# A change to a kernel

A Trainium2 kernel in raw Bass. Each change is traced through the code before it is run; then its result is given, and at the end why.

## The inputs

From the reference program:

~~~python
D_MODEL = 1024
BATCH = 1
SEQ = 256
DEPTH = 2
N_MIXERS = 2
D_FF = 2816
HG_HEADS = 8
HG_KEY = D_MODEL // HG_HEADS
HG_VAL = D_MODEL // HG_HEADS
HG_CHUNK = 64
FOX_HEADS = 16
FOX_HEAD_DIM = D_MODEL // FOX_HEADS
Q_BLOCK = 128
N_HG_LAYERS = (DEPTH + 1) // 2
N_FOX_LAYERS = DEPTH // 2
EPS = 1e-6
MASK_VALUE = -1e30
MIN_GATE = 1e-30
DEPTH_2 = 1
CHUNK = 64
SB_HEADS = 8
SB_HEAD_DIM = 64
SB_WIDTH = SB_HEADS * SB_HEAD_DIM
DA_HEADS = 4
DA_HEAD_DIM = 64
DA_V_DIM = 2 * DA_HEAD_DIM
DA_QK_WIDTH = DA_HEADS * 2 * DA_HEAD_DIM
DA_V_WIDTH = DA_HEADS * DA_V_DIM
N_SUB = 3
NEG = -1e30
IN_SIZES = (SB_WIDTH, SB_WIDTH, SB_WIDTH, DA_QK_WIDTH, DA_QK_WIDTH, DA_V_WIDTH, D_MODEL, D_MODEL)
IN_WIDTH = sum(IN_SIZES)
IN_SPLITS = tuple(int(v) for v in np.cumsum(IN_SIZES)[:-1])
_drawn_inputs = setup_inputs
def setup_inputs(seed=0):
    out = dict(first_inputs(seed))
    for name, value in second_inputs(seed + 1).items():
        if name != "x":
            out[name + "_2"] = value
    return out
def setup_inputs(seed=0):
    import zlib
    import numpy as np
    out = dict(_drawn_inputs(seed))
    spreads = {}
    factors = {'fox_q_norm_g': 7.245,
     'fox_k_norm_g': 8.0,
     'b_ada_2': 4.715,
     'da_lambda_q1_2': 40.574,
     'da_lambda_k1_2': 64.0,
     'da_lambda_q2_2': 2.96,
     'da_subln_2': 12.908}
    for name, (base, spread) in spreads.items():
        noise = np.random.default_rng([zlib.crc32(name.encode()), seed]).standard_normal(out[name].shape)
        drawn = base * np.exp(spread * noise) if base else spread * noise
        out[name] = __import__('jax').numpy.asarray(drawn.astype(out[name].dtype))
    for name, factor in factors.items():
        out[name] = (out[name] * factor).astype(out[name].dtype)
    return out
~~~

## The kernel

This version passes the check below. Parts that the changes do not touch are left out, as marked.

~~~python
import math
from contextlib import ExitStack
import numpy as np
import concourse.bass as bass
import concourse.mybir as mybir
from concourse.alu_op_type import AluOpType as ALU
F32 = mybir.dt.float32
F32R = mybir.dt.float32r
U8 = mybir.dt.uint8
ACT = mybir.ActivationFunctionType
AX_X = mybir.AxisListType.X
P = 128
T = 256
TILES = T // P
D = 1024
KD = D // P
# ... lines 17 to 19 left out
COLS = 512
HALF = D // COLS
SLOT = 4 * COLS
SLOTS = 4
# ... lines 24 to 27 left out
DA_H, DA_D, DA_V = 4, 64, 128
# ... lines 29 to 51 left out
def shape_tables():
# ... lines 53 to 69 left out
    bias = np.zeros((P, DA_H, P + T))
    for h in range(DA_H):
        for first, n, at in ((0, P, 0), (P, T, P)):
# ... lines 73 to 76 left out
    def __init__(self, kind, chunks, filled, seen, name, turned=None, norm=None):
        self.kind, self.chunks, self.filled = kind, chunks, tuple(filled)
        self.ffn, self.kept = seen["ffn"], seen["kept"]
        self.result = seen["result"]
        self.name, self.turned, self.norm = name, turned, norm
def plan():
    filled, stages = [0] * SLOTS, []
    seen = {"ffn": 0, "kept": 0, "result": 0}
    def add(kind, chunks, **more):
# ... lines 86 to 95 left out
        if kind in ("ffn", "out"):
# ... lines 97 to 111 left out
class InOrder:
    def __init__(self, engine, sem):
        self.engine, self.sem, self.n = engine, sem, 0
    def mark(self, instruction):
        self.n += 1
        instruction.then_inc(self.sem, 1)
    def wait(self):
        self.engine.wait_ge(self.sem, self.n)
    def __call__(self, instruction):
        self.mark(instruction)
        self.wait()
def positive(n):
    return not isinstance(n, int) or n > 0
def build(nc, a, out):
# ... lines 126 to 128 left out
    with ctx:
        def sb(name, shape, dtype=F32):
            return ctx.enter_context(nc.sbuf_tensor(name, shape, dtype))
        def sem(name):
            return ctx.enter_context(nc.semaphore(name))
# ... lines 134 to 137 left out
        w_hi = sb("w_hi", [P, SLOTS, SLOT], F32R)
        w_lo = sb("w_lo", [P, SLOTS, SLOT], F32R)
# ... lines 140 to 148 left out
        mod_gate = sb("mod_gate", [P, 3, KD])
        c_silu = sb("c_silu", [P, KD])
        lb = sb("lb", [P, 6, HG_H])
        small = sb("small", [P, 400])
# ... lines 153 to 156 left out
        hT_last_hi = sb("hT_last_hi", [P, 2, P], F32R)
        hT_last_lo = sb("hT_last_lo", [P, 2, P], F32R)
        ps = ctx.enter_context(nc.psum_tensor("ps", [P, 8, COLS], F32))
        C = {n: consts[:, i * P:(i + 1) * P] for i, n in enumerate(CONSTS)}
        causal_wide = consts[:, 7 * P:9 * P]
        ident = C["ident"]
# ... lines 163 to 167 left out
        hg_g_col, q_g_col, k_g_col, subln_col = (cols[:, 112 + i:113 + i] for i in range(4))
        bada_cols = cols[:, ROWS_A:ROWS_A + 72].rearrange("p (i m k) -> p i m k", i=3, m=3)
# ... lines 170 to 176 stand in the diff
        h_ss, h_std, h_rstd = (small[:, 352 + 16 * i:368 + 16 * i] for i in range(3))
        d_max, d_nmax, d_sum, d_rinv = (small[:, 256 + 16 * i:272 + 16 * i].rearrange("p (h n) -> p h n", h=DA_H)
                                        for i in range(4))
        d_ss, d_std, d_rstd = (small[:, 320 + 8 * i:328 + 8 * i] for i in range(3))
        def region(at, *shape):
            n = math.prod(shape)
            r = arena[:, at:at + n]
            if len(shape) == 2:
                return r.rearrange("p (a b) -> p a b", a=shape[0])
            if len(shape) == 3:
                return r.rearrange("p (a b c) -> p a b c", a=shape[0], b=shape[1])
            return r
# ... lines 189 to 195 stand in the diff
        ada_acc = [region(8192 + ADA_FOLD * i, ADA_FOLD) for i in range(2)]
        ada_turned = region(8192 + 2 * ADA_FOLD, ADA_FOLD)
        ada_sel = lb[:, 0:4, :].rearrange("p a b -> p (a b)")
        hg_v, hg_g = region(0, TILES, D), region(2048, TILES, D)
        hg_z, hg_qT, hg_sq = (region(4096, TILES, D) for _ in range(3))
        hg_qrow, hg_o = (region(6144, TILES, D) for _ in range(2))
        hg_tot = region(6144, 2048)
# ... lines 203 to 241 left out
        split_used = [sem(f"split_used{s}") for s in range(SLOTS)]
# ... lines 243 to 252 left out
        x_ready = sem("x_ready")
        squares, stds = sem("squares"), sem("stds")
        src_ready = sem("src_ready")
        turned = sem("turned")
        actT_hi_ready, actT_ready = sem("actT_hi_ready"), sem("actT_ready")
# ... lines 258 to 265 left out
        act_step, dve_step, pool_step = sem("act_step"), sem("dve_step"), sem("pool_step")
        ada_loaded = [sem("ada_loaded0"), sem("ada_loaded1")]
        ada_scaled, ada_by4, ada_by2, ada_summed = (sem(n) for n in ("ada_scaled", "ada_by4", "ada_by2", "ada_summed"))
# ... lines 269 to 274 stand in the diff
        hg_totaled, hg_upd, hg_scored, hg_masked, hg_crossed, hg_copied = (sem(n) for n in (
            "hg_totaled", "hg_upd", "hg_scored", "hg_masked", "hg_crossed", "hg_copied"))
# ... lines 277 to 288 left out
        da_scored, da_max, da_exp, da_p, da_pT, da_pT_ready, da_y = (sem(n) for n in (
            "da_scored", "da_max", "da_exp", "da_p", "da_pT", "da_pT_ready", "da_y"))
# ... lines 291 to 297 stand in the diff
        for layer, i in ((0, 0), (0, 1), (1, 0), (1, 1)):
            w_in = tiled(a["ffn_w_in"][layer, i])
            ffn_w.append((w_in[:, :, 0:F], w_in[:, :, F:2 * F], a["ffn_w_out"][layer, i]))
        for i in (1, 2):
            ffn_w.append((tiled(a[f"ffn{i}_w_gate_2"][0]), tiled(a[f"ffn{i}_w_up_2"][0]), a[f"ffn{i}_w_down_2"][0]))
# ... lines 303 to 307 left out
        def acc(half, t):
            return ps[:, HALF * t + half, :]
# ... lines 310 to 312 left out
        def result_done(engine, st, t):
            if t == 0:
# ... lines 315 to 320 stand in the diff
            return 0, st.filled[0] + c - 1
        following = {id(st): nxt for st, nxt in zip(stages, stages[1:] + [None])}
# ... lines 323 to 326 left out
        def _(sp):
            def free(s, n):
                if positive(n):
                    sp.wait_ge(lo_ready[s], n)
# ... lines 331 to 358 left out
            for st in stages:
# ... lines 360 to 379 left out
                else:
# ... lines 381 to 383 left out
                            proj_pair(st, i)
                    elif st.chunks > 2:
# ... lines 386 to 394 stand in the diff
            nc.gpsimd.memset(eps_col, EPS).then_inc(eps_ready, 1)
            pool.wait_ge(levels_loaded, 16)
# ... lines 397 to 400 left out
            pool.wait_ge(turned, 4 * (by_name["hg_out"].turned + 1))
# ... lines 402 to 404 left out
            def ada_unit(n):
# ... lines 406 to 411 left out
                nc.gpsimd.tensor_tensor(r[:, 0:4, :], r[:, 0:4, :], r[:, 4:8, :], ALU.add).then_inc(ada_by4, 1)
                pool.wait_ge(ada_by4, n + 1)
                nc.gpsimd.tensor_tensor(r[:, 0:2, :], r[:, 0:2, :], r[:, 2:4, :], ALU.add).then_inc(ada_by2, 1)
# ... lines 415 to 417 left out
                nc.gpsimd.tensor_tensor(ada_acc[j % 2][:, at:at + ADA_U], r[:, 0, :], r[:, 1, :], ALU.add).then_inc(ada_summed, 1)
                pool.wait_ge(ada_summed, n + 1)
            half = 3 * ADA_N // 2
            for first in (0, half):
                if first:
                    pool.wait_ge(turned, 4 * (by_name["fox_out"].turned + 1))
# ... lines 424 to 429 stand in the diff
            nc.gpsimd.dma_start(tm_bias.rearrange("p h n -> p (h n)"), a["da_bias"]).then_inc(bias_loaded, 16)
        @block.tensor
        def _(pe):
            def three(to, hi, lo, whi, wlo, start, stop):
                nc.tensor.matmul(to, hi, whi, start=start, stop=False, skip_group_check=True)
                nc.tensor.matmul(to, hi, wlo, start=False, stop=False, skip_group_check=True)
                return nc.tensor.matmul(to, lo, whi, start=False, stop=stop, skip_group_check=True)
            def turn_tile(st, src, t):
                pe.wait_ge(src_ready, 2 * st.turned + t + 1)
                for k in range(KD):
                    last = nc.tensor.transpose(ps[:, 2 * t + k // 4, (k % 4) * P:(k % 4 + 1) * P],
                                               src[:, t, k * P:(k + 1) * P], ident)
                    if k % 4 == 3:
                        last.then_inc(turned, 1)
            def turn_next(st, t):
                nxt = following[id(st)]
                if nxt is not None and nxt.norm is not None:
                    turn_tile(nxt, xn, t)
            def tile_product(st, to, b, t, between=None):
                tok = slice(t * P, (t + 1) * P)
                for k in range(KD):
                    s, w = 2 * b + k // 4, slice((k % 4) * COLS, (k % 4 + 1) * COLS)
                    if k == KD - 2 and between is not None:
                        between()
                    if k % 4 == 0:
                        pe.wait_ge(actT_ready, 4 * st.turned + 2 * t + k // 4 + 1)
                        pe.wait_ge(lo_ready[s], st.filled[s] + 1)
                    last = three(to, actT_hi[:, k, tok], actT_lo[:, k, tok], w_hi[:, s, w], w_lo[:, s, w],
                                 k == 0, k == KD - 1)
                    if k % 4 == 3 and t == TILES - 1:
                        last.then_inc(split_used[s], 1)
                return last
            def rounded_first(st, to, t, between=None):
                tok = slice(t * P, (t + 1) * P)
                for s in range(2):
                    pe.wait_ge(actT_hi_ready, 4 * st.turned + 2 * t + s + 1)
                    pe.wait_ge(lo_ready[s], st.filled[s] + 1)
                    for kk in range(4):
                        k, w = 4 * s + kk, slice(kk * COLS, (kk + 1) * COLS)
                        for half in (w_hi, w_lo):
                            nc.tensor.matmul(to, actT_hi[:, k, tok], half[:, s, w], start=k == 0 and half is w_hi, stop=False,
                                             skip_group_check=True)
                for s in range(2):
                    if s and between is not None:
                        between()
                    pe.wait_ge(actT_ready, 4 * st.turned + 2 * t + s + 1)
                    for kk in range(4):
                        k, w = 4 * s + kk, slice(kk * COLS, (kk + 1) * COLS)
                        last = nc.tensor.matmul(to, actT_lo[:, k, tok], w_hi[:, s, w], start=False, stop=k == KD - 1,
                                                skip_group_check=True)
                    if t == TILES - 1:
# ... lines 481 to 493 stand in the diff
                if st.norm >= 6:
# ... lines 495 to 497 left out
            def ffn(st):
                filled, n = st.filled, st.ffn * NF
                def up(c, s):
# ... lines 501 to 513 left out
                    last.then_inc(split_used[slot], 1)
# ... lines 515 to 527 left out
                def down(c, start):
                    pe.wait_ge(hT_ready, st.ffn * (NF - 1) + c + 1)
# ... lines 530 to 533 left out
                    last.then_inc(split_used[2], 1)
                def down_half(s, f, t, start=False, stop=False, hi=hT_hi, lo=hT_lo, at=0):
                    tok = slice((t - at) * P, (t - at + 1) * P)
                    for half in range(HALF):
                        w = slice(f * D + half * COLS, f * D + (half + 1) * COLS)
                        last = three(acc(half, t), hi[:, f, tok], lo[:, f, tok], w_hi[:, s, w], w_lo[:, s, w], start, stop)
                    return last
# ... lines 541 to 560 left out
                early = nxt is not None and st.result < 6
                pe.wait_ge(hT_ready, (st.ffn + 1) * (NF - 1))
# ... lines 563 to 565 left out
                for t in range(TILES):
                    for f in range(2):
                        last = down_half(2, f, t)
                    if t == 0:
                        turn_hidden_tile(NF - 1, 1)
# ... lines 571 to 583 stand in the diff
                    pe.wait_ge(kept0, st.kept + 2 * i + b - 1)
                    pe.wait_ge(kept1, st.kept + 2 * i + b - 1)
                for s in (2 * b, 2 * b + 1):
                    pe.wait_ge(lo_ready[s], filled[s] + i + 1)
                    for t in range(TILES):
                        tok = slice(t * P, (t + 1) * P)
                        for kk in range(4):
                            k = 4 * (s % 2) + kk
                            w = slice(kk * COLS, (kk + 1) * COLS)
                            last = three(acc(b, t), actT_hi[:, k, tok], actT_lo[:, k, tok],
                                         w_hi[:, s, w], w_lo[:, s, w], k == 0, k == KD - 1)
                        if s % 2 and t == 0:
# ... lines 596 to 602 stand in the diff
                tile_product(st, acc(1, 1), 1, 1)
            def ada_select(piece):
                pe.wait_ge(sel_ready, 1)
                pe.wait_ge(ada_folded, FOLDS // 3 * (piece + 1))
                if piece:
                    pe.wait_ge(mod_ready, piece)
# ... lines 609 to 611 left out
                    last = nc.tensor.matmul(ps[32 * q:32 * q + 32, SMALL_BANK, 0:ADA_N], ada_sel, folded,
                                            start=True, stop=True)
# ... lines 614 to 622 stand in the diff
                    for t in range(TILES):
                        for h in range(HG_H):
                            last = nc.tensor.transpose(ps[:, 4 + 2 * t + h // 4, (h % 4) * P:(h % 4 + 1) * P],
                                                       src[:, t, h * P:(h + 1) * P], ident)
                            if h % 4 == 3:
                                last.then_inc(hg_turned, 1)
                def unit(c, t, between=None):
# ... lines 630 to 632 left out
                    for s in (2 * b, 2 * b + 1):
# ... lines 634 to 640 left out
                        if t:
                            last.then_inc(split_used[s], 1)
# ... lines 643 to 716 left out
            def fox(st):
# ... lines 718 to 724 left out
                def unit(c, t, between=None):
# ... lines 726 to 728 left out
                    for s in (2 * b, 2 * b + 1):
# ... lines 730 to 736 left out
                        if t:
                            last.then_inc(split_used[s], 1)
# ... lines 739 to 752 left out
                def turn(half, banks):
                    for t in range(TILES):
                        pe.wait_ge(fx_normed, 2 * half + t + 1)
                    for n, bank in enumerate(banks):
                        if bank == 5:
                            pe.wait_ge(fx_negc_ready, 3)
                        for kk in range(2):
                            for t in range(TILES):
                                at = COLS * (1 - n // 2) + (2 * (n % 2) + kk) * P
                                last = nc.tensor.transpose(ps[:, bank, kk * T + t * P:kk * T + (t + 1) * P],
                                                           fx_qk[half][:, t, at:at + P], ident)
                        last.then_inc(fx_turned, 1)
                def score(g):
                    first = (4, 1)[g % 2]
# ... lines 767 to 790 left out
                def turn_p(g):
                    first = (4, 1)[g % 2]
# ... lines 793 to 850 left out
            def token_mixer(st):
# ... lines 852 to 867 left out
                def turn(at, first):
                    for k in range(4):
                        for t in range(TILES):
                            last = nc.tensor.transpose(ps[:, first + k // 2, (k % 2) * T + t * P:(k % 2) * T + (t + 1) * P],
                                                       tm_p[:, t, at + k * P:at + (k + 1) * P], ident)
                    last.then_inc(tm_turned, 1)
# ... lines 874 to 951 left out
                def branch_unit(n, half, t, between=None):
# ... lines 953 to 969 left out
                    if t:
                        last.then_inc(split_used[s], 1)
# ... lines 972 to 985 left out
                pe.wait_ge(mod_ready, 3)
# ... lines 987 to 1039 left out
            nc.tensor.transpose(ps[:, SMALL_BANK, 0:48], rows_a[0:48, :], ident[0:48, 0:48]).then_inc(cols_turned, 1)
            def turn_vectors():
                pe.wait_ge(rows_loaded, 16 * 11)
                nc.tensor.transpose(ps[:, HT_BANK, 0:ROWS_A], rows_a[0:ROWS_A, :], ident[0:ROWS_A, 0:ROWS_A])
                nc.tensor.transpose(ps[:, HT_BANK, P:P + 72], rows_b[0:72, :], ident[0:72, 0:72]).then_inc(cols_turned, 1)
# ... lines 1045 to 1058 left out
        def _(act):
            step = InOrder(act, act_step)
            def split_hi(s, n):
                act.wait_ge(raw_loaded[s], 32 * (n + 1))
                if positive(n):
                    act.wait_ge(split_used[s], n)
                nc.scalar.copy(w_hi[:, s, :], raw[:, s, :]).then_inc(hi_ready[s], 1)
            def turn(st, b):
                act.wait_ge(turned, 4 * st.turned + b + 1)
                src, ks, tok = turned_bank(b)
                if st.name == "hg_out":
                    last = nc.scalar.activation(actT_hi[:, ks, tok], src, ACT.Copy, scale=hg_g_col)
                elif st.norm is None:
                    last = nc.scalar.copy(actT_hi[:, ks, tok], src)
                else:
                    for kk in range(4):
                        k = ks.start + kk
                        if st.norm < 6:
                            last = nc.scalar.activation(actT_hi[:, k, tok], src[:, kk, :], ACT.Copy,
                                                        scale=norm_cols[:, st.norm * KD + k:st.norm * KD + k + 1])
                        else:
                            i = st.norm - 6
                            if b == kk == 0:
                                act.wait_ge(mod_ready, i + 1)
                            last = nc.scalar.activation(actT_hi[:, k, tok], src[:, kk, :], ACT.Identity,
                                                        bias=modc[:, i, 0, k:k + 1], scale=mod_scale[:, i, k:k + 1])
                last.then_inc(actT_hi_ready, 1)
            def norm(st, t):
                n = st.norm
                if n:
                    act.wait_ge(x_ready, 2 * (n - 1) + t + 1)
                else:
                    act.wait_ge(x_loaded[t], 16)
                nc.scalar.activation(junk[:, t, :], x[:, t, :], ACT.Square, accum_out=n_ss[:, t:t + 1]).then_inc(squares, 1)
                act.wait_ge(squares, 2 * n + t + 1)
                nc.scalar.activation(n_std[:, t:t + 1], n_ss[:, t:t + 1], ACT.Sqrt, bias=eps_col, scale=1.0 / D).then_inc(stds, 1)
            def post(st, t):
# ... lines 1096 to 1106 stand in the diff
            def second_chunk(st):
                if st.kind == "ffn":
                    split_hi(3, st.filled[3])
            def after_ffn(st, nxt):
                post(st, 0)
                if nxt is None:
# ... lines 1113 to 1133 left out
            def wide(st):
                if st.norm >= 6:
                    act.wait_ge(gate_wide, st.norm - 6 + 1)
                    nc.scalar.copy(gate_row.rearrange("p (h n) -> p h n", h=HALF), ps[:, HT_BANK:HT_BANK + 2, :])\
                        .then_inc(gate_row_ready, 1)
            def ffn(st):
                filled, n = st.filled, st.ffn * NF
                def turned_hi(c):
                    act.wait_ge(hT_turned, st.ffn * (NF + 1) + c + 1)
                    nc.scalar.copy(hT_hi[:, :, :], ps[:, HT_BANK, :].rearrange("p (f t) -> p f t", f=2)).then_inc(hT_hi_ready, 1)
                def silu(c, between=None):
# ... lines 1145 to 1148 left out
                    act.wait_ge(split_used[1], filled[1] + c + 1)
# ... lines 1150 to 1166 left out
                def last_hi(t):
                    act.wait_ge(hT_turned, st.ffn * (NF + 1) + NF + t)
                    if t:
                        act.wait_ge(result0_done, st.result + 1)
# ... lines 1171 to 1177 left out
            def hgrn(st):
# ... lines 1179 to 1181 left out
                def keep(c):
                    act.wait_ge(proj0_done, st.kept + c + 1)
                    nc.scalar.copy(hg_kept(c, 0), acc(c % 2, 0) if c else ps[:, UP_BANK, :]).then_inc(kept0, 1)
                def gate(c, t):
# ... lines 1186 to 1188 left out
                    else:
                        act.wait_ge(split_used[2 * b + 1], st.filled[2 * b + 1] + st.chunks // 2)
                    nc.scalar.activation(hg_g[:, t, b * COLS:(b + 1) * COLS], acc(b, t), ACT.Silu).then_inc(hg_gate, 1)
# ... lines 1192 to 1199 left out
                for b in range(4):
# ... lines 1201 to 1203 left out
                    nc.scalar.activation(hg_kT[:, t, at], ps[:, 4 + b, :], ACT.Sigmoid, scale=-1.0).then_inc(hg_k, 1)
# ... lines 1205 to 1218 left out
                for t in range(TILES):
                    act.wait_ge(hg_out, t + 1)
                    nc.scalar.activation(hg_sq[:, t, :].rearrange("p (h n) -> p h n", h=2),
                                         ps[:, 4 + 2 * t:6 + 2 * t, :], ACT.Square).then_inc(hg_squared, 1)
                load_sqrt()
                for t in range(TILES):
                    act.wait_ge(hg_mean, t + 1)
                    n = slice(t * HG_H, (t + 1) * HG_H)
                    nc.scalar.activation(h_std[:, n], h_ss[:, n], ACT.Sqrt, bias=eps_col, scale=1.0 / P).then_inc(hg_std, 1)
# ... lines 1228 to 1235 left out
            def fox(st):
# ... lines 1237 to 1246 left out
                def gate(c, t):
# ... lines 1248 to 1250 left out
                    else:
                        act.wait_ge(split_used[2 * b + 1], st.filled[2 * b + 1] + st.chunks // 2)
# ... lines 1253 to 1272 left out
                def exps(g):
                    s = fx_s[g % 2]
                    act.wait_ge(fx_max, g + 1)
                    for i in range(8):
# ... lines 1277 to 1279 left out
                        nc.scalar.activation(s[:, at], s[:, at], ACT.Exp, bias=f_nmax[:, n:n + 1],
                                             accum_out=f_sum[:, n:n + 1]).then_inc(fx_exp, 1)
# ... lines 1282 to 1328 left out
            def token_mixer(st):
# ... lines 1330 to 1349 left out
                def sb_weights(j):
                    w = sb_e[j % 2]
                    diag = w.rearrange("p h (b n) -> p h b n", n=P)[:, :, 0::2, :]
# ... lines 1353 to 1368 left out
                def da_weights(h):
                    p = da_probs[h % 2]
                    act.wait_ge(da_max, h + 1)
                    for qb, at in ((0, slice(0, P)), (1, slice(P, P + T))):
                        for sub in range(2):
                            i = 2 * qb + sub
                            nc.scalar.activation(p[:, sub, at], p[:, sub, at], ACT.Exp, bias=d_nmax[:, h, i:i + 1],
                                                 accum_out=d_sum[:, h, i:i + 1]).then_inc(da_exp, 1)
# ... lines 1377 to 1435 left out
                for t in range(TILES):
                    nc.scalar.activation(yd_sqs[:, t, :], ps[:, 4 + t, :], ACT.Square).then_inc(yd_sq, 1)
                split_hi(2, mix.filled[2])
                act.wait_ge(yd_mean, 1)
                nc.scalar.activation(d_std, d_ss, ACT.Sqrt, bias=eps_col, scale=1.0 / DA_V).then_inc(yd_std, 1)
# ... lines 1441 to 1443 left out
                for b in range(2):
                    nc.scalar.activation(actT_hi[:, 4 + 2 * b:6 + 2 * b, :], ps[:, b, :].rearrange("p (k t) -> p k t", k=2),
                                         ACT.Copy, scale=subln_s_col).then_inc(yd_hi, 1)
# ... lines 1447 to 1463 left out
            nc.scalar.dma_start(ident, a["consts"][:, 0:P]).then_inc(ident_loaded, 16)
# ... lines 1465 to 1484 left out
            nc.scalar.dma_start(zf_raw[:, :, :], tiled(a["fox_w_in"][0])[:, :, 4 * D:FOX_IN]).then_inc(zf_loaded, 16)
# ... lines 1486 to 1502 left out
        def _(dve):
# ... lines 1504 to 1508 left out
            def turn(st, b):
                dve.wait_ge(actT_hi_ready, 4 * st.turned + b + 1)
                src, ks, tok = turned_bank(b)
                lo, hi = actT_lo[:, ks, tok], actT_hi[:, ks, tok].bitcast(F32)
                if st.name == "hg_out":
                    last = nc.vector.scalar_tensor_tensor(lo, src, hg_g_col, hi, ALU.mult, ALU.subtract)
                elif st.norm is None:
                    last = nc.vector.tensor_tensor(lo, src, hi, ALU.subtract)
                elif st.norm < 6:
                    for kk in range(4):
                        k = ks.start + kk
                        last = nc.vector.scalar_tensor_tensor(lo[:, kk, :], src[:, kk, :],
                                                              norm_cols[:, st.norm * KD + k:st.norm * KD + k + 1],
                                                              hi[:, kk, :], ALU.mult, ALU.subtract)
                else:
                    i = st.norm - 6
                    if b >= 2:
                        dve.wait_ge(actT_ready, 4 * st.turned + b - 1)
                    whole = modulated[:, b % 2, :].rearrange("p (k t) -> p k t", k=4)
                    for kk in range(4):
                        k = ks.start + kk
                        step.mark(nc.vector.tensor_scalar(whole[:, kk, :], src[:, kk, :], mod_scale[:, i, k:k + 1],
                                                          modc[:, i, 0, k:k + 1], ALU.mult, ALU.add))
                    step.wait()
                    last = nc.vector.tensor_tensor(lo, whole, hi, ALU.subtract)
                last.then_inc(actT_ready, 1)
            def norm(st, t):
# ... lines 1536 to 1549 stand in the diff
                                             ps[:, SMALL_BANK, 0:ADA_N].rearrange("p (m k) -> p m k", m=3),
                                             bada_cols[:, piece, :, :], ALU.add))
                step(nc.vector.scalar_tensor_tensor(mod_scale[:, piece, :], modc[:, piece, 1, :], 1.0,
                                                    pre_cols[:, piece, :], ALU.add, ALU.mult))
                nc.vector.scalar_tensor_tensor(mod_gate[:, piece, :], modc[:, piece, 2, :], RESID[piece],
                                               post_cols[:, piece, :], ALU.mult, ALU.mult).then_inc(mod_ready, 1)
            def residual(st, t):
                if st.result < 6:
                    result_done(dve, st, t)
                    for half in range(HALF):
                        at = x[:, t, half * COLS:(half + 1) * COLS]
                        last = nc.vector.scalar_tensor_tensor(at, acc(half, t), 1.0 if st.kind == "out" else 0.5, at,
                                                              ALU.mult, ALU.add)
                        if half == 0:
                            step.mark(last)
# ... lines 1565 to 1578 stand in the diff
            def after_ffn(st, nxt):
                if st.result < 6:
# ... lines 1581 to 1585 left out
                if nxt is None:
                    residual(st, 1)
                    return
# ... lines 1589 to 1600 stand in the diff
                norm(nxt, 0)
                split_lo(0, nxt.filled[0])
                turn(nxt, 0)
                split_lo(1, nxt.filled[1])
                if st is not None:
                    residual(st, 1)
                turn(nxt, 1)
                norm(nxt, 1)
# ... lines 1609 to 1615 stand in the diff
                    dve.wait_ge(hT_hi_ready, st.ffn * (NF - 1) + c + 1)
                    nc.vector.tensor_tensor(hT_lo[:, :, :], ps[:, HT_BANK, :].rearrange("p (f t) -> p f t", f=2),
# ... lines 1618 to 1642 left out
                if st.norm in (5, 6):
                    modulation(st.norm - 5)
# ... lines 1645 to 1650 stand in the diff
                    with dve.Fori(1, NF - 1) as c:
                        middle(c)
# ... lines 1653 to 1661 left out
            def last_lo(st, t):
                dve.wait_ge(hT_last_rounded, 2 * st.ffn + t + 1)
                nc.vector.tensor_tensor(hT_last_lo[:, :, :], ps[:, HT_BANK + t, 0:2 * P].rearrange("p (f t) -> p f t", f=2),
                                        hT_last_hi[:, :, :].bitcast(F32), ALU.subtract).then_inc(hT_last_ready, 1)
            def hgrn(st):
# ... lines 1667 to 1669 left out
                def keep(c):
                    s = 2 * (c % 2) + 1
                    dve.wait_ge(split_used[s], st.filled[s] + c // 2 + 1)
                    nc.vector.tensor_copy(hg_kept(c, 1), acc(c % 2, 1) if c else ps[:, UP_BANK + 1, :]).then_inc(kept1, 1)
                def spread(v, h):
                    return v.unsqueeze(2).to_broadcast([P, D // (2 * h), h])
                def update(n):
                    h, last_level = LEVELS[n], n == len(LEVELS) - 1
                    for t in range(TILES):
# ... lines 1679 to 1683 left out
                        if not last_level or t == 1:
                            nc.vector.tensor_tensor(q, q, spread(tot[:, :, 0], h), ALU.mult).then_inc(hg_upd, 1)
                        if not last_level or t == 0:
                            nc.vector.tensor_tensor(k, k, spread(tot[:, :, 1], h), ALU.mult).then_inc(hg_upd, 1)
                        if not last_level:
                            to = hg_totals(t, 2 * h).rearrange("p n two -> p (n two)")
                            nc.vector.tensor_tensor(to, tot[:, :, 0], tot[:, :, 1], ALU.mult).then_inc(hg_totaled, 1)
# ... lines 1691 to 1724 left out
                step.wait()
# ... lines 1726 to 1730 left out
                for t in range(TILES):
                    nc.vector.tensor_tensor(hg_Q[:, t, :], hg_qT[:, t, :], hg_f[:, t, :], ALU.mult).then_inc(hg_qf, 1)
# ... lines 1733 to 1757 left out
                for t in range(TILES):
                    dve.wait_ge(hg_squared, t + 1)
                    n = slice(t * HG_H, (t + 1) * HG_H)
                    nc.vector.tensor_reduce(h_ss[:, n], hg_sq[:, t, :].rearrange("p (g n) -> p g n", n=P),
                                            AX_X, ALU.add).then_inc(hg_mean, 1)
                for t in range(TILES):
# ... lines 1764 to 1774 left out
                    step.wait()
# ... lines 1776 to 1783 left out
            def fox(st):
# ... lines 1785 to 1787 left out
                def keep(c):
                    s = 2 * (c % 2) + 1
                    dve.wait_ge(split_used[s], st.filled[s] + c // 2 + 1)
# ... lines 1791 to 1795 left out
                def mean(half):
                    for t in range(TILES):
                        dve.wait_ge(fx_squared, 2 * half + t + 1)
                        at = 32 * half + 16 * t
                        nc.vector.tensor_reduce(f_ss[:, at:at + 16], fx_sq[:, t, :].rearrange("p (g n) -> p g n", n=FOX_D),
                                                AX_X, ALU.add).then_inc(fx_mean, 1)
# ... lines 1802 to 1833 left out
                def masked_max(g):
                    s, first = fx_s[g % 2], (4, 1)[g % 2]
# ... lines 1836 to 1851 left out
                def turned_p(g):
                    dve.wait_ge(fx_pT, g + 1)
                    first = (4, 1)[g % 2]
# ... lines 1855 to 1909 left out
                step.wait()
# ... lines 1911 to 1916 left out
                step.wait()
# ... lines 1918 to 1926 left out
            def token_mixer(st):
# ... lines 1928 to 1932 left out
                def keep(c):
                    s = 2 * (c % 2) + 1
                    dve.wait_ge(split_used[s], st.filled[s] + c // 2 + 1)
# ... lines 1936 to 1957 left out
                def biased_max(h):
# ... lines 1959 to 1967 left out
                    step.wait()
                    nc.vector.tensor_scalar(d_nmax[:, h, :], d_max[:, h, :], -1.0, None, ALU.mult).then_inc(da_max, 1)
                def difference(h):
# ... lines 1971 to 1977 left out
                    step.wait()
                    for qb, at in blocks:
                        nc.vector.scalar_tensor_tensor(p[:, 0, at], p[:, 1, at], d_rinv[:, h, 2 * qb + 1:2 * qb + 2], p[:, 0, at],
                                                       ALU.mult, ALU.add).then_inc(da_p, 1)
# ... lines 1982 to 1986 left out
                def gated(n, half, t):
                    at = half * COLS
                    dve.wait_ge(tm_gates, 2 * n + t + 1)
                    if t:
                        dve.wait_ge(split_used[2 * n + half], mix.filled[2 * n + half] + 1)
# ... lines 1992 to 1994 left out
                    nc.vector.tensor_tensor(g, g, ps[:, 6 + half, :], ALU.mult).then_inc(branch_gated, 1)
                    if n:
# ... lines 1997 to 1999 left out
                        if half:
                            step.wait()
# ... lines 2002 to 2008 left out
                nc.vector.tensor_scalar(neg_lam_col, ps[:, 5, 0:1], -1.0, None, ALU.mult).then_inc(lam_ready, 1)
# ... lines 2010 to 2045 left out
                split_lo(0, mix.filled[0])
                split_lo(1, mix.filled[1])
# ... lines 2048 to 2053 stand in the diff
                dve.wait_ge(yd_std, 1)
                step(nc.vector.reciprocal(d_rstd, d_std))
                for t in range(TILES):
                    nc.vector.tensor_tensor(tm_yd[:, t, :].rearrange("p (h n) -> p h n", h=DA_H),
                                            ps[:, 4 + t, :].rearrange("p (h n) -> p h n", h=DA_H),
                                            d_rstd[:, 4 * t:4 * t + 4].unsqueeze(2).to_broadcast([P, DA_H, DA_V]), ALU.mult)\
# ... lines 2060 to 2082 left out
            def vectors():
# ... lines 2084 to 2086 left out
                step.wait()
# ... lines 2088 to 2096 left out
                nc.vector.tensor_reduce(ada_sel, ident.rearrange("p (q c) -> p c q", q=4), AX_X, ALU.add).then_inc(sel_ready, 1)
# ... lines 2098 to 2105 left out
                nc.vector.scalar_tensor_tensor(lam_one_col, lam_exps[:, 0:1], LAMBDA_INIT, lam_exps[:, 1:2],
                                               ALU.add, ALU.subtract).then_inc(lam_one, 1)
# ... lines 2108 to 2140 left out
~~~

## The check

Each version is built for the chip and then run in the instruction-level simulator with its race detector on. The run must end, and the outputs must be finite and agree with the reference within bounds. A version can fail by a data race, a semaphore race, a deadlock, NaN or inf, wrong values, a read of memory that it has not written, or a refusal by the build. The simulator fills memory that was never written with NaN and refuses most reads of bytes that still belong to an earlier tile. The race detector takes semaphore waits and drains, with what follows from them, as order. Queue order serves between TensorE's matmuls and transposes, except in the row-tile case below; on another engine it does not order a compute instruction's write after an earlier compute instruction's read, whatever the distance. It also counts as data races, when nothing orders them, two engines on one PSUM bank and 32-partition quadrant, reads included; two matmuls from different row tiles of one tiling mode into one bank and quadrant; and two Pool instructions in which different Q7 cores both read or both write the same 16 partitions, the cores being counted from each operand's start partition. A wait on an engine's compute instruction covers its earlier compute instructions. Most reads of SBUF or PSUM bytes last written under another tensor's name are refused, padding included.

## Change 1, to the kernel above

~~~diff
--- before.py
+++ after.py
@@ -170,7 +170,7 @@
         n_ss, n_std, n_rstd = small[:, 0:4], small[:, 4:8], small[:, 8:12]
         eps_col = small[:, 12:13]
         lam_col, neg_lam_col, q_g8_col, subln_s_col = (small[:, 13 + i:14 + i] for i in range(4))
-        sqrt_col = small[:, 17:18]
+        sqrt_col, p_ss, p_bias = small[:, 17:18], small[:, 18:20], small[:, 20:22]
         f_ss, f_std, f_rstd = small[:, 32:96], small[:, 96:160], small[:, 160:224]
         f_nmax, f_sum, f_rinv, f_max = (small[:, 256 + 32 * i:288 + 32 * i] for i in range(4))
         f_pick = small[:, 384:384 + FOX_H]
@@ -189,7 +189,8 @@
         xn = region(0, TILES, D)
         junk = region(2048, TILES, D)
         gate_diag = region(4096, KD, P)
-        modulated = region(4096, 2, 4 * P)
+        last_diag = region(14336, KD, P)
+        modulated = region(7168, 2, 4 * P)
         gate_row = region(16384, D)
         rows_a, rows_b = region(8704, P), region(8832, P)
         ada_raw = region(5120, 2, KD, ADA_U)
@@ -269,6 +270,7 @@
         ada_block, ada_folded, sel_ready = sem("ada_block"), sem("ada_folded"), sem("sel_ready")
         ada_reduced, mod_ready = sem("ada_reduced"), sem("mod_ready")
         diag_ready, gate_wide, gate_row_ready = sem("diag_ready"), sem("gate_wide"), sem("gate_row_ready")
+        post_half, post_sum = sem("post_half"), sem("post_sum")
         post_sq, post_std, sqrt_loaded = sem("post_sq"), sem("post_std"), sem("sqrt_loaded")
         hg_turned, hg_q, hg_sig, hg_k = sem("hg_turned"), sem("hg_q"), sem("hg_sig"), sem("hg_k")
         hg_kT_ready, hg_qf, hg_zeroed = (sem(n) for n in ("hg_kT_ready", "hg_qf", "hg_zeroed"))
@@ -291,7 +293,7 @@
         yd_sq, yd_mean, yd_std, yd_normed, yd_turned, yd_hi, yd_ready, tm_gates = (sem(n) for n in (
             "yd_sq", "yd_mean", "yd_std", "yd_normed", "yd_turned", "yd_hi", "yd_ready", "tm_gates"))
         branch_gated, branch_half = sem("branch_gated"), sem("branch_half")
-        stored = sem("stored")
+        stored, x_half = sem("stored"), sem("x_half")
         def tiled(w):
             return w.rearrange("(k p) n -> p k n", p=P)
         ffn_w = []
@@ -315,6 +317,13 @@
                 engine.wait_ge(result0_done, st.result + 1)
             else:
                 engine.wait_ge(split_used[3], st.filled[3] + (2 if st.kind == "ffn" else 1))
+        def half_done(engine, st, t):
+            if st.kind == "ffn":
+                engine.wait_ge(post_half, (1 if st.result == 6 else 4) + t)
+            elif t == 0:
+                engine.wait_ge(post_half, 3)
+            else:
+                engine.wait_ge(split_used[1], st.filled[1] + 1)
         def first_slot(st, c):
             if isinstance(c, int) and c < 2:
                 return ((0, st.filled[0]), (3, st.filled[3]))[c]
@@ -386,9 +395,14 @@
                         with sp.Fori(1, st.chunks // 2) as i:
                             proj_pair(st, i)
             for t in range(TILES):
-                sp.wait_ge(x_ready, 2 * 8 + t + 1)
-                nc.sync.dma_start(out[0, t * P:(t + 1) * P, :], x[:, t, :]).then_inc(stored, 16)
-            sp.wait_ge(stored, 32)
+                for half in range(HALF):
+                    at = slice(half * COLS, (half + 1) * COLS)
+                    if half:
+                        sp.wait_ge(x_ready, 2 * 8 + t + 1)
+                    else:
+                        sp.wait_ge(x_half, t + 1)
+                    nc.sync.dma_start(out[0, t * P:(t + 1) * P, at], x[:, t, at]).then_inc(stored, 16)
+            sp.wait_ge(stored, 64)
         @block.gpsimd
         def _(pool):
             step = InOrder(pool, pool_step)
@@ -424,6 +438,8 @@
                 ada_load(first)
                 ada_load(first + 1)
                 for n in range(first, first + half):
+                    if n == first + half // 2:
+                        pool.wait_ge(actT_ready, 4 * ((8 if first else 4) + 1))
                     ada_unit(n)
                     if n + 2 < first + half:
                         ada_load(n + 2)
@@ -481,13 +497,15 @@
                         last.then_inc(split_used[s], 1)
                 return last
             def first_chunk(st, banks, tile0_done):
-                rounded_first(st, banks[0], 0, lambda: turn_tile(st, xn, 1)).then_inc(tile0_done, 1)
+                def between():
+                    turn_tile(st, xn, 1)
+                    if st.kind == "ffn" and st.norm >= 6:
+                        gate_wide_row(st.norm - 6)
+                rounded_first(st, banks[0], 0, between).then_inc(tile0_done, 1)
                 rounded_first(st, banks[1], 1)
             def after_first_chunk(st):
                 if st.norm == 0:
                     turn_vectors()
-                if st.norm >= 6:
-                    gate_wide_row(st.norm - 6)
                 if st.norm == 5:
                     ada_select(0)
             def after_second_chunk(st):
@@ -571,13 +589,24 @@
                     else:
                         last.then_inc(split_used[2], 1)
                     pe.wait_ge(hT_last_ready, 2 * st.ffn + t + 1)
-                    for f in range(2):
-                        if f and t and early:
-                            turn_next(st, 0)
-                        last = down_half(3, f, t, stop=f == 1, hi=hT_last_hi, lo=hT_last_lo, at=t)
+                    if early:
+                        for f in range(2):
+                            if f and t:
+                                turn_next(st, 0)
+                            last = down_half(3, f, t, stop=f == 1, hi=hT_last_hi, lo=hT_last_lo, at=t)
+                    else:
+                        for half in range(HALF):
+                            for f in range(2):
+                                w = slice(f * D + half * COLS, f * D + (half + 1) * COLS)
+                                last = three(acc(half, t), hT_last_hi[:, f, :], hT_last_lo[:, f, :],
+                                             w_hi[:, 3, w], w_lo[:, 3, w], False, f == 1)
+                            if half == 0:
+                                last.then_inc(post_half, 1)
                     last.then_inc(split_used[3] if t else result0_done, 1)
                 if not early:
                     turn_next(st, 0)
+                    if nxt is not None:
+                        gate_wide_row(nxt.norm - 6)
             def chunk(st, i, b):
                 filled = st.filled
                 if not (isinstance(i, int) and i == 0):
@@ -596,7 +625,9 @@
                             last.then_inc(proj0_done, 1)
                     last.then_inc(split_used[s], 1)
             def out_proj(st, src):
-                tile_product(st, acc(0, 0), 0, 0, lambda: turn_tile(st, src, 1))
+                last = tile_product(st, acc(0, 0), 0, 0, lambda: turn_tile(st, src, 1))
+                if st.result >= 6:
+                    last.then_inc(post_half, 1)
                 tile_product(st, acc(1, 0), 1, 0).then_inc(result0_done, 1)
                 tile_product(st, acc(0, 1), 0, 1)
                 turn_next(st, 0)
@@ -614,9 +645,10 @@
                 last.then_inc(ada_reduced, 1)
             def gate_wide_row(i):
                 pe.wait_ge(diag_ready, i + 1)
+                diag = last_diag if i == 2 else gate_diag
                 for k in range(KD):
                     last = nc.tensor.matmul(ps[:, HT_BANK + k // 4, (k % 4) * P:(k % 4 + 1) * P], C["ones"],
-                                            gate_diag[:, k, :], start=True, stop=True)
+                                            diag[:, k, :], start=True, stop=True)
                 last.then_inc(gate_wide, 1)
             def hgrn(st):
                 def turn(src, kind):
@@ -1096,11 +1128,16 @@
                 i = st.result - 6
                 if i < 0:
                     return
+                half_done(act, st, t)
+                nc.scalar.activation(junk[:, t, 0:COLS], acc(0, t), ACT.Square, accum_out=p_ss[:, t:t + 1]).then_inc(post_sum, 1)
+                act.wait_ge(post_sum, 4 * i + 2 * t + 1)
+                nc.scalar.activation(p_bias[:, t:t + 1], p_ss[:, t:t + 1], ACT.Identity, bias=eps_col, scale=1.0 / D)\
+                    .then_inc(post_sum, 1)
                 result_done(act, st, t)
-                nc.scalar.activation(junk[:, t, :].rearrange("p (h n) -> p h n", h=HALF), ps[:, HALF * t:HALF * t + HALF, :],
-                                     ACT.Square, accum_out=n_ss[:, 2 + t:3 + t]).then_inc(post_sq, 1)
+                nc.scalar.activation(junk[:, t, COLS:D], acc(1, t), ACT.Square, accum_out=n_ss[:, 2 + t:3 + t]).then_inc(post_sq, 1)
                 act.wait_ge(post_sq, 2 * i + t + 1)
-                nc.scalar.activation(n_std[:, 2 + t:3 + t], n_ss[:, 2 + t:3 + t], ACT.Sqrt, bias=eps_col, scale=1.0 / D)\
+                act.wait_ge(post_sum, 4 * i + 2 * t + 2)
+                nc.scalar.activation(n_std[:, 2 + t:3 + t], n_ss[:, 2 + t:3 + t], ACT.Sqrt, bias=p_bias[:, t:t + 1], scale=1.0 / D)\
                     .then_inc(post_std, 1)
             def load_sqrt():
                 nc.scalar.activation(sqrt_col, eps_col, ACT.Sqrt).then_inc(sqrt_loaded, 1)
@@ -1536,14 +1573,13 @@
                 dve.wait_ge(stds, 2 * st.norm + t + 1)
                 step(nc.vector.reciprocal(n_rstd[:, t:t + 1], n_std[:, t:t + 1]))
                 nc.vector.tensor_scalar(xn[:, t, :], x[:, t, :], n_rstd[:, t:t + 1], None, ALU.mult).then_inc(src_ready, 1)
-            def diagonal_gate(st):
-                if st.norm >= 6:
-                    i = st.norm - 6
-                    dve.wait_ge(mod_ready, i + 1)
-                    dve.wait_ge(actT_ready, 4 * st.turned + 4)
-                    nc.vector.tensor_tensor(gate_diag, ident.unsqueeze(1).to_broadcast([P, KD, P]),
-                                            mod_gate[:, i, :].unsqueeze(2).to_broadcast([P, KD, P]), ALU.mult)\
-                        .then_inc(diag_ready, 1)
+            def diagonal_gate(i):
+                dve.wait_ge(mod_ready, i + 1)
+                if i:
+                    dve.wait_ge(gate_wide, i)
+                nc.vector.tensor_tensor(last_diag if i == 2 else gate_diag, ident.unsqueeze(1).to_broadcast([P, KD, P]),
+                                        mod_gate[:, i, :].unsqueeze(2).to_broadcast([P, KD, P]), ALU.mult)\
+                    .then_inc(diag_ready, 1)
             def modulation(piece):
                 dve.wait_ge(ada_reduced, piece + 1)
                 step(nc.vector.tensor_tensor(modc[:, piece, :, :],
@@ -1565,14 +1601,23 @@
                     step.wait()
                     last.then_inc(x_ready, 1)
                 else:
+                    for half in range(HALF):
+                        at = slice(half * COLS, (half + 1) * COLS)
+                        if half:
+                            dve.wait_ge(post_sq, 2 * (st.result - 6) + t + 1)
+                        else:
+                            dve.wait_ge(post_sum, 4 * (st.result - 6) + 2 * t + 1)
+                        step.mark(nc.vector.tensor_tensor(xn[:, t, at], acc(half, t), gate_row[:, at], ALU.mult))
                     dve.wait_ge(post_std, 2 * (st.result - 6) + t + 1)
                     step(nc.vector.reciprocal(n_rstd[:, 2 + t:3 + t], n_std[:, 2 + t:3 + t]))
-                    for half in range(HALF):
-                        at = slice(half * COLS, (half + 1) * COLS)
-                        step.mark(nc.vector.scalar_tensor_tensor(xn[:, t, at], acc(half, t), n_rstd[:, 2 + t:3 + t],
-                                                                 gate_row[:, at], ALU.mult, ALU.mult))
-                    step.wait()
-                    nc.vector.tensor_tensor(x[:, t, :], x[:, t, :], xn[:, t, :], ALU.add).then_inc(x_ready, 1)
+                    if following[id(st)] is not None:
+                        nc.vector.scalar_tensor_tensor(x[:, t, :], xn[:, t, :], n_rstd[:, 2 + t:3 + t], x[:, t, :],
+                                                       ALU.mult, ALU.add).then_inc(x_ready, 1)
+                    else:
+                        for half, done in ((0, x_half), (1, x_ready)):
+                            at = slice(half * COLS, (half + 1) * COLS)
+                            nc.vector.scalar_tensor_tensor(x[:, t, at], xn[:, t, at], n_rstd[:, 2 + t:3 + t], x[:, t, at],
+                                                           ALU.mult, ALU.add).then_inc(done, 1)
             def second_chunk(st):
                 if st.kind == "ffn":
                     split_lo(3, st.filled[3])
@@ -1589,12 +1634,15 @@
                 norm(nxt, 0)
                 residual(st, 1)
                 turn(nxt, 0)
-                turn(nxt, 1)
-                norm(nxt, 1)
+                if nxt.norm >= 6:
+                    norm(nxt, 1)
+                    turn(nxt, 1)
+                else:
+                    turn(nxt, 1)
+                    norm(nxt, 1)
                 second_chunk(nxt)
                 turn(nxt, 2)
                 turn(nxt, 3)
-                diagonal_gate(nxt)
             def after_out(st, nxt):
                 if st is not None:
                     residual(st, 0)
@@ -1609,7 +1657,6 @@
                 second_chunk(nxt)
                 turn(nxt, 2)
                 turn(nxt, 3)
-                diagonal_gate(nxt)
             def ffn(st):
                 filled, n = st.filled, st.ffn * NF
                 def turned_lo(c):
@@ -1645,6 +1692,8 @@
                 if st.norm in FOLD_IN:
                     for c in range(1, NF - 1):
                         middle(c)
+                        if c == 4 and st.norm in (5, 6):
+                            diagonal_gate(st.norm - 5)
                         if c in FOLD_AT:
                             fold(FOLD_IN[st.norm] + FOLD_AT.index(c))
                 else:
@@ -2048,6 +2097,7 @@
                 rest_ya(0)
                 keep(9)
                 rest_ya(1)
+                diagonal_gate(2)
                 dve.wait_ge(yd_sq, 2)
                 nc.vector.tensor_reduce(d_ss, yd_sqs.rearrange("p t (h n) -> p (t h) n", n=DA_V), AX_X, ALU.add).then_inc(yd_mean, 1)
                 gated(0, 0, 0)
~~~

### Trace

1. Hunks in order.
- `p_ss`, `p_bias`: `small` columns 18:22.
- `last_diag` at arena 14336..15360. `modulated` moves from 4096 to 7168..8192.
- Semaphores `post_half`, `post_sum`, `x_half`, and the new `half_done`.
- The sync engine stores `out` in four halves, with the final wait at 64.
- Pool: a mid-half wait on `actT_ready`.
- `first_chunk` calls `gate_wide_row` in `between`, and it leaves `after_first_chunk`.
- Late-ffn down loop goes half-outer, with `post_half`; `gate_wide_row(nxt.norm - 6)` at its end.
- `out_proj` increments `post_half`. `gate_wide_row` picks the diagonal.
- `post` squares per half.
- `diagonal_gate(i)`: called at c == 4 and in the mixer.
- `residual` multiplies by the gate before the std. `after_ffn` reorders `norm(nxt, 1)`.

2. Small columns. `sqrt_col` is 17:18 and `f_ss` starts at 32; 18:22 lie between all printed views. A hidden view there cannot be excluded. `p_ss` is written through `accum_out`, `p_bias` by Identity, both before their reads.

3. Arena. `ADA_N` fills `"p (m k) -> p m k", m=3` with 8 columns each, so it is 24. `half = 3 * ADA_N // 2` is 36, giving 72 units over the 72×128 modulation columns, hence ADA_U = 128. `ada_raw` is 2·8·128 = 2048 words, 5120..7168. Does `modulated` overlap it? No: it begins at 7168 and ends at 8192, where `ada_acc` begins. `gate_diag` at 4096..5120 now meets neither `modulated` nor `ada_raw`, so the dropped wait on `actT_ready` is no longer needed there. The mixer's other regions are in left-out lines, so 14336 cannot be compared with them.

4. Pool wait. The turned indices run 0 (ffn), 1 (hgrn), 2 (hg_out), 3, 4 (ffns), 5 (fox), 6 (fox_out), 7, 8 (ffns). The waits are 20 at unit 18 and 36 at unit 54, that is, the `actT` of the norm-3 and norm-6 ffns. Can DVE be stuck in the norm-2 or norm-5 ffn on a fold that needs a later unit? The body of `FOLD_IN` is left out. One equal share per ffn gives 18 units each for norms 2, 3, 5 and 6, exactly the cut. Piece 0 (units 0..23) is finished by norm 3, and piece 1 (24..47) by norm 5, as `ada_select` needs. Nothing printed forms a cycle. Norm 6's own `actT` needs only `mod_ready` 1.

5. Diagonals. In the norm-5 ffn, `modulation(0)` comes before the loop, and c = 4 lies in 1..9 (NF = 2816/256 = 11). `diagonal_gate(0)` therefore finds `mod_ready` 1. In norm 6, i = 1 waits `mod_ready` 2 from `modulation(1)` and `gate_wide` 1 from `first_chunk`, so overwriting `gate_diag` follows the PE reads. In the mixer, i = 2 waits `gate_wide` 2, issued at the end of the norm-6 ffn. Is `mod_ready` 3 raised earlier by DVE itself? The DVE line is left out. The PE waits `pe.wait_ge(mod_ready, 3)` early in its mixer body, and DVE's `keep(9)` and `rest_ya(1)` precede the new call. PE work after its wait feeds these, so `modulation(2)` should be earlier. `diag_ready` counts 1, 2, 3 match `i + 1`.

6. `gate_wide_row` moves. Norm 6 gives i = 0 in `between`. The end of that ffn gives i = 1, and norm 8 gives i = 2; the mixer is not of kind ffn, so none runs twice. For i = 0 and i = 1, banks HT_BANK and HT_BANK+1 last held the hidden transposes. The PE has waited `hT_last_ready` for t = 1, which follows ACT's and DVE's reads. Could the first chunk's banks be these? In the earlier code the row was written straight after `rounded_first` with only a wait on `diag_ready`, and it would have wiped an unread chunk; that code passes, so the banks differ.

7. `gate_row` overwrite. Formerly `diag_ready` came after `residual(st, 1)` in DVE order, which ordered ACT's copy after the reads of the old row. That is gone. For norm 8, `between` runs `turn_tile(st, xn, 1)` first; it waits `src_ready` from `norm(nxt, 1)`, which follows `residual(st, 1)` and its step waits. For the mixer, `gate_wide_row(1)` follows only `turn_next(st, 0)`, hence only `residual(st, 0)`. So could ACT's `wide` overwrite the row while `residual(st, 1)` reads it? ACT's call is in left-out lines but unchanged. In the old code `gate_wide` depended on `diag_ready`, which waited `actT_ready, 4 * st.turned + 4`, which needs ACT's `turn(nxt, 3)`. Hence `wide` must stand after that turn on ACT, or the old code would deadlock. `turn(nxt, 3)` waits for tile 1's transposes, hence `norm(nxt, 1)`, hence the completed residual. Closed.

8. `post_half`. Norm-6 ffn: 1, 2. `out_proj` with result 7: 3. Last ffn: 4, 5. `half_done` asks 1+t, 3, 4+t. For out, t = 1, it asks `split_used[1]` at filled+1, incremented by `tile_product(st, acc(0, 1), 0, 1)` at k = 7 with t = 1, the last product of bank 2. The reordered down loop accumulates the same terms; hi/lo tiles are indexed `[:, f, :]`, equal to the old `tok` of 0..128. `result0_done` and `split_used[3]` remain on the last matmul of half 1, so `last_hi(1)` still waits for every read.

9. PSUM sharing. ACT squares bank 2t while the PE writes 2t+1, a different bank. DVE reads half 0 after `post_sum` 4i+2t+1, raised by that square (1, 3; 5, 7; 9, 11), and half 1 after `post_sq`. No pair of engines meets on a bank.

10. ACT chain. `p_bias` waits for its sum. Sqrt waits `post_sq` and `post_sum` 4i+2t+2. The bias is ss0/D + eps, and Sqrt adds ss1/D: the same mean. Reuse of `p_bias` in the next i follows Sqrt through `post_std`, DVE, `x_ready` and ACT's `norm`. The earlier junk and `xn` writes in the out stage follow `post_half` 3, whose matmul comes after the `between` transposes of the source, so the PE reads are complete.

11. Residual. The two gate products are marked; `step(reciprocal)` waits for all marks before `xn` is read. Multiplying by rstd afterwards changes only rounding. `norm(nxt, 0)` overwrites `xn` only after `stds`, which follows `x_ready`.

12. `after_ffn` order. DVE runs turn 0, norm 1, turn 1. In `rounded_first`, the PE needs `actT_ready`+1, then `src_ready`+2, then `actT_ready`+2: the same order. ACT's `norm(nxt, 1)` needs `residual(st, 1)`, already issued. No cycle.

13. Stores. `x_half` is raised once per tile; `x_ready` is 16 + t + 1 in the final stage, whose `following` is None. Four DMAs of 16 make 64, waited for in full.

14. Weighing. The riskiest new access is ACT's copy into `gate_row` for the mixer, closed by `wide` necessarily following `turn(nxt, 3)`. What remains is unseen: arena 14336 in the mixer, and the fold schedule behind the Pool wait. No printed line shows a fault, so a pass is forecast.

Verdict before the run: it passes the check (chance of passing: 80 in 100).

### Result

The version passed the check. It also gave the right result on a Trainium2 chip.

## Why change 1 passed

A near version failed with a data race:

~~~text
PsumBankConflict: PSUM bank conflict (core 0): DVE READ(ps) and the earlier Activation READ(ps) both use PSUM bank 0, partitions 0-31, and nothing orders them: the earlier instruction is Activation instruction #646 and engine DVE is only synchronized with Activation instructions through #645.
Prior Instruction I-7336 : ACT Activation wait:S[post_half]>=1 out=[dt.float32@arena_set+2048:[[17408, 128], [1, 512]], dt.float32@small_set+18:[[400, 128], [1, 1]]] in=[dt.float32@ps_set:[[4096, 128], [1, 512]], 0, 1, 0] func=ActivationFunctionType.Square  update:S[post_sum]++1
[cut]
~~~

From that version to this one:

~~~diff
--- before.py
+++ after.py
@@ -1605,7 +1605,7 @@
                         at = slice(half * COLS, (half + 1) * COLS)
                         if half:
-                            result_done(dve, st, t)
+                            dve.wait_ge(post_sq, 2 * (st.result - 6) + t + 1)
                         else:
-                            half_done(dve, st, t)
+                            dve.wait_ge(post_sum, 4 * (st.result - 6) + 2 * t + 1)
                         step.mark(nc.vector.tensor_tensor(xn[:, t, at], acc(half, t), gate_row[:, at], ALU.mult))
                     dve.wait_ge(post_std, 2 * (st.result - 6) + t + 1)
~~~

The easiest place to break is the split residual. For each half of a result, ACT squares `acc(half, t)` while DVE multiplies the same bank by `gate_row`. In the near version DVE waited `half_done(dve, st, t)`, the PE event on which ACT also starts. For the first late ffn both then begin at `post_half` 1.

The message names that pair: ACT's Square, `wait:S[post_half]>=1`, instruction #646, and a DVE read, both in bank 0, partitions 0-31, with DVE synchronized only through #645. Both accesses are reads, yet the check counts two engines on one bank and quadrant, reads included. The Trainium skill's PSUM page measured a ScalarE read with a VectorE read there as `PSUM_COLLISION`.

This version orders DVE behind ACT. Half 0 waits `post_sum` at `4 * (st.result - 6) + 2 * t + 1`. ACT adds two per tile, square first, so the squares raise 1, 3, 5, 7, 9, 11 and the biases the even values. Half 1 waits `post_sq`, raised by the second square; in the near version it waited `result_done(dve, st, t)`, as ACT does, so it likely had the same conflict (not run on its own). ACT can still square bank 2t+1 while DVE reads bank 2t: different banks.

The trace in hindsight. The forecast was right. Step 9 decided it, with its `post_sum` values recounted as 1, 3; 5, 7; 9, 11. Steps 2 to 7 rested partly on left-out lines: other views of `small`, the mixer's arena use at 14336, the body of the folds, DVE's `modulation(2)`, the value of HT_BANK, and the place of ACT's `wide` call. The pass settles these for the simulated run: no race, deadlock or wrong value came of them. Step 7 reached its order by inference from the old `diagonal_gate` wait; the result agrees with it but does not show the line.

To carry over. When a reduction on one engine and a product on another both read a PSUM bank as soon as the matmul ends, check that the second reader waits for the first reader's increment and not only for the matmul's.
